# A change to a kernel

A Trainium2 kernel in Tile for eight cores. Each change is traced through the code before it is run; then its result is given, and at the end why.

## The inputs

From the reference program:

~~~python
D_MODEL = 2048
BATCH = 1
SEQ = 512
DEPTH = 1
CHUNK = 64
Q_BLOCK = 2 * CHUNK
MIX_WIDTH = D_MODEL
ATTN_WIDTH = MIX_WIDTH // 2
ATTN_HEADS = 8
ATTN_HEAD_DIM = ATTN_WIDTH // ATTN_HEADS
LRU_WIDTH = MIX_WIDTH - ATTN_WIDTH
LRU_BLOCKS = 8
LRU_BLOCK_DIM = LRU_WIDTH // LRU_BLOCKS
CONV_WIDTH = 4
LRU_C = 8.0
OFF_Q = 0
OFF_K = OFF_Q + ATTN_WIDTH
OFF_V = OFF_K + ATTN_WIDTH
OFF_F = OFF_V + ATTN_WIDTH
OFF_LX = OFF_F + ATTN_HEADS
OFF_LY = OFF_LX + LRU_WIDTH
IN_COLS = OFF_LY + LRU_WIDTH
PEER_HEADS = 8
PEER_N_KEYS = 128
PEER_N_EXPERTS = PEER_N_KEYS * PEER_N_KEYS
PEER_QUERY_DIM = 256
PEER_HALF = PEER_QUERY_DIM // 2
PEER_TOPK = 16
PEER_TOKEN_BLOCK = 128
N_ADA = 6
EPS = 1e-6
kernel_name = 'hymba_fox_rglru_peer_adaln'
_drawn_inputs = setup_float32
def setup_float32(seed: int = 0) -> dict:
    key = jax.random.key(0)
    ks = jax.random.split(key, 26)
    f32 = jnp.float32
    L, D = DEPTH, D_MODEL
    def nrm(k, shape, scale):
        return jax.random.normal(k, shape, f32) * scale
    a0 = jax.random.uniform(ks[12], (L, LRU_WIDTH), f32, 0.9, 0.999) ** (1.0 / LRU_C)
    return {
        'x': nrm(ks[0], (BATCH, SEQ, D), 1.0),
        'c': nrm(ks[1], (BATCH, D), 1.0),
        'w_ada': nrm(ks[2], (L, D, N_ADA * D), 0.5 * D ** -0.5),
        'b_ada': nrm(ks[3], (L, N_ADA * D), 0.01),
        'g_mix': 1.0 + nrm(ks[4], (L, D), 0.05),
        'w_in': nrm(ks[5], (L, D, IN_COLS), D ** -0.5),
        'b_f': jax.random.uniform(ks[6], (L, ATTN_HEADS), f32, 1.0, 4.0),
        'conv_w': nrm(ks[7], (L, CONV_WIDTH, LRU_WIDTH), CONV_WIDTH ** -0.5),
        'conv_b': nrm(ks[8], (L, LRU_WIDTH), 0.01),
        'lru_w_a': nrm(ks[9], (L, LRU_BLOCKS, LRU_BLOCK_DIM, LRU_BLOCK_DIM), LRU_BLOCK_DIM ** -0.5),
        'lru_b_a': nrm(ks[10], (L, LRU_WIDTH), 0.01),
        'lru_w_x': nrm(ks[11], (L, LRU_BLOCKS, LRU_BLOCK_DIM, LRU_BLOCK_DIM), LRU_BLOCK_DIM ** -0.5),
        'lru_b_x': nrm(ks[13], (L, LRU_WIDTH), 0.01),
        'lru_lambda': jnp.log(a0) - jnp.log1p(-a0),
        'g_attn_out': 1.0 + nrm(ks[14], (L, ATTN_WIDTH), 0.05),
        'g_lru_out': 1.0 + nrm(ks[15], (L, LRU_WIDTH), 0.05),
        'w_out': nrm(ks[16], (L, MIX_WIDTH, D), MIX_WIDTH ** -0.5),
        'g_ffn': 1.0 + nrm(ks[17], (L, D), 0.05),
        'peer_w_q': nrm(ks[18], (L, D, PEER_HEADS * PEER_QUERY_DIM), D ** -0.5),
        'peer_k1': nrm(ks[19], (L, PEER_HEADS, PEER_N_KEYS, PEER_HALF), PEER_HALF ** -0.5),
        'peer_k2': nrm(ks[20], (L, PEER_HEADS, PEER_N_KEYS, PEER_HALF), PEER_HALF ** -0.5),
        'peer_u': nrm(ks[21], (L, PEER_N_EXPERTS, D), D ** -0.5),
        'peer_v': nrm(ks[22], (L, PEER_N_EXPERTS, D), 1.0),
        'g_final': 1.0 + nrm(ks[23], (D,), 0.05),
    }
def setup_float32(seed=0):
    import zlib
    import numpy as np
    out = dict(_drawn_inputs(seed))
    spreads = {}
    factors = {'conv_b': 3.893,
     'lru_b_a': 39.652,
     'lru_b_x': 8.0,
     'g_attn_out': 2.847,
     'g_lru_out': 2.672}
    for name, (base, spread) in spreads.items():
        noise = np.random.default_rng([zlib.crc32(name.encode()), seed]).standard_normal(out[name].shape)
        drawn = base * np.exp(spread * noise) if base else spread * noise
        out[name] = __import__('jax').numpy.asarray(drawn.astype(out[name].dtype))
    for name, factor in factors.items():
        out[name] = (out[name] * factor).astype(out[name].dtype)
    return out
def setup_inputs():
    return {k: jnp.asarray(v).astype(jnp.bfloat16) for k, v in setup_float32(0).items()}
~~~

## The kernel

This version passes the check below. Parts that the changes do not touch are left out, as marked.

~~~python
import numpy as np
import concourse.bass as bass
import concourse.tile as tile
from concourse import mybir
F32 = mybir.dt.float32
BF = mybir.dt.bfloat16
U32 = mybir.dt.uint32
ALU = mybir.AluOpType
ACT = mybir.ActivationFunctionType
AX = mybir.AxisListType
GROUPS = [list(range(8))]
A8 = ("core_a", "core_b", "hbm")
EPS = 1e-6
# ... lines 14 to 53 left out
def kernel(tc, ins, outs):
    nc = tc.nc
    x, c, w_ada, b_ada = ins["x"], ins["c"], ins["w_ada"], ins["b_ada"]
    out = outs[0]
    V, S, G, P = nc.vector, nc.scalar, nc.gpsimd, nc.tensor
    pid = nc.partition_id()
# ... lines 60 to 63 left out
    with ExitStack() as es:
        cp = es.enter_context(tc.sbuf_pool(name="const", bufs=1))
        blk = es.enter_context(tc.sbuf_pool(name="blk", bufs=13))
        big = es.enter_context(tc.sbuf_pool(name="big", bufs=1))
        es2 = ExitStack()
        wk = es2.enter_context(tc.sbuf_pool(name="wk", bufs=2))
        tf = es2.enter_context(tc.sbuf_pool(name="tf", bufs=11))
        th = es2.enter_context(tc.sbuf_pool(name="th", bufs=11))
        ps = es.enter_context(tc.psum_pool(name="ps", bufs=8))
        def bank(shape=(128, 512), dt=F32):
            t = ps.tile(list(shape), dt, tag="b", name="pb")
            return t
        def blkt(shape, dt=BF):
            return blk.tile(shape, dt, tag="blk", name="blk")
        cf = cp.tile([128, 512], F32, name="cf")
        cb = cp.tile([128, 576], BF, name="cb")
# ... lines 80 to 85 stand in the diff
        onesb, trib, allb = cb[:, 288:320], cb[:, 320:448], cb[:, 448:576]
        wada_v = w_ada[0, :, :].rearrange("(k p) (j d) -> p k j d", p=128, j=6)
        def load_ada(j):
            t0 = blkt([128, 8, 256])
            t1 = blkt([128, 8, 256])
            for h, t in ((0, t0), (1, t1)):
                nc.sync.dma_start(out=t[:], in_=wada_v[:, 8 * h:8 * h + 8, j, bass.ds(pid * 256, 256)])
            return t0, t1
        def load_x(i):
            t = blkt([128, 2048])
            nc.sync.dma_start(out=t[:], in_=x[0, 128 * i:128 * i + 128, :])
            xt.append(t)
        xt = []
        ada = {}
# ... lines 100 to 111 stand in the diff
        win = big.tile([128, 16, 641], BF, name="win", tag="S1")
        w_in = ins["w_in"][0, :, :].rearrange("(k p) n -> p k n", p=128)
        def load_win(o, d, n):
            nc.sync.dma_start(out=win[:, :, d:d + n], in_=w_in[:, :, bass.ds(pid * n + o, n)])
        load_win(3080, 256, 128)
        def colload(name, src, n=1):
            t = cp.tile([128, n], BF, name=name + "_b")
            with nc.allow_non_contiguous_dma("small"):
                nc.sync.dma_start(out=t[:], in_=src)
            f = cp.tile([128, n], F32, name=name)
            G.tensor_copy(f[:], t[:])
            return f
        def vec(n):
            return ins[n][0, :].rearrange("(p o) -> p o", o=1)
        lam = colload("lam", vec("lru_lambda"))
        cw = colload("cw", ins["conv_w"][0, :, :].rearrange("i c -> c i"), 4)
# ... lines 128 to 130 left out
        lwa = cp.tile([128, 128], BF, name="lwa")
        nc.sync.dma_start(out=lwa[:], in_=ins["lru_w_a"][0, 0, :, :])
        lwx = cp.tile([128, 128], BF, name="lwx")
        nc.sync.dma_start(out=lwx[:], in_=ins["lru_w_x"][0, 0, :, :])
# ... lines 135 to 138 left out
        bf8 = cp.tile([1, 1], BF, name="bf8")
        nc.sync.dma_start(out=bf8[:], in_=ins["b_f"][0:1, bass.ds(pid, 1)])
        bf8f = cp.tile([1, 1], F32, name="bf8f")
        G.tensor_copy(bf8f[:], bf8[:])
        load_win(0, 0, 128)
        load_win(1024, 128, 128)
        gat = colload("gat", vec("g_attn_out"))
# ... lines 146 to 152 stand in the diff
            src = ins["peer_u"][0, 128 * e:128 * e + 128, :]
            if e in PEU:
                nc.sync.dma_start(out=R[:, e % 4, :], in_=src)
                return
            for a in range(4):
                nc.sync.dma_start(out=R[32 * a:32 * a + 32, e % 4, :].rearrange("p (g f) -> p g f", g=4),
                                  in_=src[:, 512 * a:512 * a + 512].rearrange("(g i) f -> i g f", g=4))
# ... lines 160 to 163 left out
        def permute(e, q):
            S.copy(block(e)[:, 4 * q:4 * q + 4, :].rearrange("p m (r j) -> p m r j", r=8),
                   R[:, e % 4, :].rearrange("p (r m j) -> p m r j", r=8, m=16)[:, 4 * q:4 * q + 4])
            if q == 3:
                load_u(e + 4)
        def transpose_q(e, q):
            pb = bank([128, 512], BF)
            for k in range(4):
                P.transpose(pb[:, 128 * k:128 * k + 128], uT[e][:, 4 * q + k, :], identb)
            S.copy(uT[e][:, 4 * q:4 * q + 4, :].rearrange("p k e -> p (k e)"), pb[:])
        def transpose_u(e):
            for q in range(4):
                permute(e, q)
                if q:
                    transpose_q(e, q - 1)
            transpose_q(e, 3)
        fills = [(e, g) for e in range(16) if e not in PEU for g in range(4)]
        def fill(n):
            for _ in range(n):
                e, g = fills.pop(0)
                V.transpose(block(e)[:, :, 32 * g:32 * g + 32],
# ... lines 185 to 192 stand in the diff
        for h in range(2):
            nc.sync.dma_start(out=wo[h][:], in_=ins["w_out"][0, :, :].rearrange("(k p) n -> p k n", p=128)[:, 8 * h:8 * h + 8, :])
        for e in range(4):
            load_u(e)
        xs = big.tile([128, 4, 256], BF, name="xs")
        nc.sync.dma_start(out=xs[:], in_=x[0, :, :].rearrange("(i p) d -> p i d", p=128)[:, :, bass.ds(pid * 256, 256)])
        wq = [R[:, 4 + h, :].rearrange("p (k n) -> p k n", k=8) for h in range(2)]
        for h in range(2):
            for r in range(8):
                nc.sync.dma_start(out=wq[h][16 * r:16 * r + 16], in_=ins["peer_w_q"][0, :, :].rearrange("(r m j) n -> r j m n", r=8, m=16)[r, :, 8 * h:8 * h + 8, :])
        kks = cp.tile([128, 2, 128], BF, name="kks")
        nc.sync.dma_start(out=kks[:, 0, :], in_=ins["peer_k1"][0, 0, :, :])
        nc.sync.dma_start(out=kks[:, 1, :], in_=ins["peer_k2"][0, 0, :, :])
        selt = cp.tile([128, 4, 64], BF, name="selt")
        nc.sync.dma_start(out=selt[:], in_=band_d[bass.ds(448 - pid * 64, 512), :].rearrange("(i p) t -> p i t", p=128))
        gfr = cp.tile([128, 512], BF, name="gfr")
        for q in range(4):
            nc.sync.dma_start(out=gfr[32 * q:32 * q + 32, :], in_=ins["g_final"][512 * q:512 * q + 512].rearrange("(o f) -> o f", o=1).to_broadcast([32, 512]))
        ms = tc.manual_schedule(engines={mybir.EngineType.PE, mybir.EngineType.Activation, mybir.EngineType.DVE})
        ms.__enter__()
        eps_c = cp.tile([128, 1], F32, name="eps_c")
        V.memset(eps_c[:], EPS)
        def rsqrt_mean(dst, src, n):
            S.activation(dst, src, ACT.Ln, scale=1.0 / n, bias=eps_c[:])
            S.activation(dst, dst, ACT.Exp, scale=-0.5)
# ... lines 218 to 222 left out
        def spread(out, hl, i, rhs, start=True, stop=True):
            for b in range(2):
                P.matmul(out, lhsT=hl[:, b, i:i + 1].to_broadcast([128, 128]), rhs=rhs,
                         start=start and b == 0, stop=stop and b == 1)
        def allgather(dst, src, pat="R p f -> S p R f"):
            with tc.collective(replica_groups=GROUPS, shared_outs=[dst], sems=1) as cc:
                (rc,) = cc.sems
                inc = cc.remote_dma_broadcast_einops(dst, src, remote_sem=rc, repeat=pat)
                cc.wait_inc(rc, inc, acquire=[dst])
        def alltoall(dst, src, pat):
            with tc.collective(replica_groups=GROUPS, shared_outs=[dst], sems=1) as cc:
                (rc,) = cc.sems
                inc = cc.remote_dma_broadcast_einops(dst, src, remote_sem=rc, rearrange=pat)
# ... lines 236 to 241 stand in the diff
        V.tensor_copy(scf[:], pc0[:])
        S.activation(sct[:], scf[:], ACT.Tanh, scale=0.5)
        V.tensor_scalar(sct[:], sct[:], 1.0, 0.5, ALU.add, ALU.mult)
        V.tensor_mul(scb[:], sct[:], scf[:])
        S.preload_act_table_set("natural_log_exp_and_others")
        def mod_mm(j):
            pm = bank([1, 256])
# ... lines 249 to 282 stand in the diff
                for k in range(8):
# ... lines 284 to 303 stand in the diff
        S.activation(sp[:, 0:1], sp[:, 0:1], ACT.Ln, bias=1.0)
        V.tensor_scalar(sp[:, 1:2], lam[:], -1.0, 0.0, ALU.mult, ALU.max)
        V.tensor_add(sp[:, 0:1], sp[:, 0:1], sp[:, 1:2])
        V.tensor_scalar(sp[:, 2:3], sp[:, 0:1], 4.0, None, ALU.mult)
        V.tensor_scalar(sp[:, 3:4], sp[:, 0:1], -4.0, None, ALU.mult)
        hb = cp.tile([128, 2], F32, name="hb")
        V.tensor_scalar(hb[:, 0:1], lba[:], 0.5, None, ALU.mult)
        V.tensor_scalar(hb[:, 1:2], lbx[:], 0.5, None, ALU.mult)
        def proj(d):
            pb = bank()
            for k in range(16):
                P.matmul(pb[:], lhsT=win[:, k, d:d + 128], rhs=ht[k], start=(k == 0), stop=(k == 15))
# ... lines 316 to 320 left out
        msg = big.tile([128, 2, 520], BF, name="msg")
# ... lines 322 to 324 left out
        V.tensor_scalar(xc[:], lx[:], cw[:, 3:4], cbv[:], ALU.mult, ALU.add)
        for s in range(1, 4):
            V.scalar_tensor_tensor(xc[:, s:512], lx[:, 0:512 - s], cw[:, 3 - s:4 - s], xc[:, s:512], ALU.mult, ALU.add)
# ... lines 328 to 331 left out
        pr_ = bank()
        P.matmul(pr_[:], lhsT=lwa[:], rhs=xcb[:], start=True, stop=True)
        pi_ = bank()
        P.matmul(pi_[:], lhsT=lwx[:], rhs=xcb[:], start=True, stop=True)
        thr, thi, tz = ftile("thr"), ftile("thi"), ftile("tz")
        S.activation(thr[:], pr_[:], ACT.Tanh, scale=0.5, bias=hb[:, 0:1])
        S.activation(tz[:], thr[:], ACT.Tanh, scale=sp[:, 2:3], bias=sp[:, 2:3])
        S.activation(thi[:], pi_[:], ACT.Tanh, scale=0.5, bias=hb[:, 1:2])
        S.preload_act_table_set("natural_log_exp_and_others")
        aa = ftile("aa")
        S.activation(aa[:], thr[:], ACT.Exp, scale=sp[:, 3:4], bias=sp[:, 3:4])
        V.scalar_tensor_tensor(thi[:], thi[:], 1.0, xc[:], ALU.add, ALU.mult)
        V.tensor_mul(thr[:], aa[:], aa[:])
        V.scalar_tensor_tensor(tz[:], thr[:], 1.0, tz[:], ALU.add, ALU.mult)
        V.tensor_scalar(tz[:], tz[:], 1e-30, None, ALU.max)
        S.activation(tz[:], tz[:], ACT.Ln)
        S.activation(tz[:], tz[:], ACT.Exp, scale=0.5)
        bfb = bank([128, 1])
        P.matmul(bfb[:], lhsT=onesf[0:1, :], rhs=bf8f[:], start=True, stop=True)
        bfc = cp.tile([128, 1], F32, name="bfc")
        V.tensor_copy(bfc[:], bfb[:])
        vn = th.tile([128, 4, 128], BF, name="vn", tag="h")
        fc = wk.tile([128, 4], F32, name="fc", bufs=1)
        for i in range(4):
            pb = bank([128, 129])
            for k in range(16):
                P.matmul(pb[:], lhsT=htt[:, k, 128 * i:128 * i + 128], rhs=win[:, k, 512:641], start=(k == 0), stop=(k == 15))
            S.copy(vn[:, i, :], pb[:, 0:128])
            V.tensor_scalar(fc[:, i:i + 1], pb[:, 128:129], bfc[:], None, ALU.add)
# ... lines 361 to 368 left out
        nls = wk.tile([128, 3], F32, name="nls", bufs=1)
# ... lines 370 to 374 left out
        V.scalar_tensor_tensor(tz[:], tz[:], 0.5, thi[:], ALU.mult, ALU.mult)
        hh = ftile("hh")
        V.tensor_tensor_scan(hh[:], aa[:], tz[:], 0.0, ALU.mult, ALU.add)
        V.tensor_mul(hh[:], hh[:], gl[:])
        sql = htile("sql")
        V.tensor_scalar(msg[:, :, 256:512], hh[:].rearrange("p (u t) -> p u t", u=2), glr[:], None, ALU.mult)
# ... lines 381 to 383 left out
        S.activation(sql[:], hh[:], ACT.Square)
        pcum = bank()
# ... lines 386 to 397 left out
        for i in range(4):
            n = 128 * (i + 1)
            pb = bank()
            P.matmul(pb[:, 0:n], lhsT=qT[:, 128 * i:n], rhs=kT[:, 0:n], start=True, stop=True)
            pl.append(pb)
        prb = []
        def softmax_a(i):
# ... lines 405 to 410 left out
            mx = wk.tile([128, 4], F32, name="mx", bufs=4)
            V.reduce_max(mx[:, 0:1], lg[:, 0:n], axis=AX.X)
            V.tensor_scalar(mx[:, 1:2], mx[:, 0:1], -1.0, None, ALU.mult)
            pr = ftile("pr")
            S.activation(pr[:, 0:n], lg[:, 0:n], ACT.Exp, bias=mx[:, 1:2], accum_out=mx[:, 2:3])
            return pr, mx
        def softmax_b(i, pr, mx):
            n = 128 * (i + 1)
            V.reciprocal(mx[:, 3:4], mx[:, 2:3])
            p = htile("prb")
            V.tensor_scalar(p[:, 0:n], pr[:, 0:n], mx[:, 3:4], None, ALU.mult)
            pt = bank([128, 512], BF)
            for j in range(i + 1):
# ... lines 424 to 430 stand in the diff
            for i in (2 * u, 2 * u + 1):
                for j in range(i + 1):
                    P.matmul(po[:, 128 * (i % 2):128 * (i % 2) + 128], lhsT=vn[:, j, :], rhs=PT[j][:, 128 * i:128 * i + 128],
                             start=(j == 0), stop=(j == i))
            V.tensor_scalar(msg[:, u, 0:256], po[:], gat[:], None, ALU.mult)
            sqa = th.tile([128, 256], BF, name="sqa", tag="h")
            S.activation(sqa[:], po[:], ACT.Square)
            pst = bank([128, 4])
            for i in range(2):
                P.matmul(pst[:, 2 + i:3 + i], lhsT=sql[:, 256 * u + 128 * i:256 * u + 128 * i + 128], rhs=onesb[:, 0:1], start=True, stop=True)
            for i in range(2):
                P.matmul(pst[:, i:i + 1], lhsT=sqa[:, 128 * i:128 * i + 128], rhs=onesb[:, 0:1], start=True, stop=True)
# ... lines 443 to 453 stand in the diff
        s2 = softmax_a(2)
# ... lines 455 to 471 stand in the diff
            for i in range(4):
                P.transpose(pb[:, 128 * i:128 * i + 128], xs[:, i, 128 * h:128 * h + 128], identb)
            S.copy(xsT[:, h, :], pb[:])
# ... lines 475 to 481 stand in the diff
        sqx = wk.tile([128, 2, 512], BF, name="sqx", bufs=1)
        zr = big.tile([128, 2, 16, 258], BF, name="zr", tag="S2")
        g2 = cp.tile([8, 256], F32, name="g2")
        def halves(ap):
            return ap.rearrange("p (a t) -> p a t", a=2)
        def wout_stats(u):
            st = wk.tile([128, 4], F32, name="st")
            V.tensor_reduce(st[:], mrg[:, u, :, 512:520].rearrange("p r (t s) -> p s r t", t=2), axis=AX.XY, op=ALU.add)
            rsm = wk.tile([128, 4], F32, name="rsm")
            rsqrt_mean(rsm[:], st[:], 1024)
            return rsm
        def wout_hilo(rsm):
            return hilo(rsm[:], 4, "rsh")
        def wout_mm(u, h):
            pp = bank([128, 2, 256])
            for a in range(2):
                for r in range(8):
                    P.matmul(pp[:, a, :], lhsT=wo[a][:, r, 128 * h:128 * h + 128], rhs=mrg[:, u, r, 256 * a:256 * a + 256],
                             start=(r == 0), stop=(r == 7))
            return pp
        def wout_scale(u, rsh):
            pb = bank([128, 4, 128])
            for i in range(4):
                spread(pb[:, i, :], rsh, i, identb)
            S.copy(mid[:, 2 + u, :], pb[:].rearrange("p a t -> p (a t)"))
        def wout_post(u, h, pp):
            rsb = halves(mid[:, 2 + u, :])
            x1T = halves(mid[:, u, :])
            t = halves(mid[:, 4 + h, :])
            V.scalar_tensor_tensor(t, pp[:], gcol[:, h:h + 1], rsb, ALU.mult, ALU.mult)
            V.tensor_add(t[:, 0, :], t[:, 0, :], xsT[:, h, 256 * u:256 * u + 256])
            V.tensor_add(x1T[:, h, :], t[:, 0, :], t[:, 1, :])
            S.activation(sqx[:, h, 256 * u:256 * u + 256], x1T[:, h, :], ACT.Square)
            V.tensor_scalar(msg2[:, u, h, 0:256], x1T[:, h, :], gcol[:, 2 + h:3 + h], None, ALU.mult)
        def wout_sums(u):
            ps2 = bank([128, 2])
            for i in range(2):
                for h in range(2):
                    P.matmul(ps2[:, i:i + 1], lhsT=sqx[:, h, 256 * u + 128 * i:256 * u + 128 * i + 128], rhs=onesb[:, 0:1],
# ... lines 521 to 523 left out
        def wout_tail(u, post):
            n = 257 if u == 0 else 256
            with tc.collective(replica_groups=GROUPS, shared_outs=[zst[:, u], zr[:, u]], sems=2) as cc:
                ra, rb = cc.sems
                inc = 0
                for h in range(2):
                    if h:
                        post()
                        wout_sums(u)
                        ia = cc.remote_dma_broadcast_einops(zst[:, u], mst[:, u], remote_sem=ra, repeat="R p f -> S p R f")
                    for a in range(8):
                        inc += cc.remote_dma_broadcast_einops(zr[:, u, 8 * h + a, 0:n], msg2[16 * a:16 * a + 16, u, h, 0:n],
# ... lines 536 to 568 stand in the diff
        kkT = cp.tile([128, 2, 128], BF, name="kkT")
        pkk = bank([128, 2, 128], BF)
        for h in range(2):
            P.transpose(pkk[:, h, :], kks[:, h, :], identb)
        S.copy(kkT[:], pkk[:])
        gbias = cp.tile([128, 16], F32, name="gbias")
        qbias = cp.tile([128, 2], F32, name="qbias")
        rs2b = wk.tile([128, 2, 256], BF, name="rs2b", bufs=1)
        def x1_rows(u):
            for i in range(2):
                pb = bank([128, 256])
                for h in range(2):
                    P.transpose(pb[:, 128 * h:128 * h + 128], mid[:, u, 256 * h + 128 * i:256 * h + 128 * i + 128], identf)
# ... lines 582 to 584 left out
        qq = wk.tile([128, 2, 512], BF, name="qq", bufs=1)
        scs = []
        def h2_stats(u):
            st2 = wk.tile([128, 2], F32, name="st2")
            V.tensor_reduce(st2[:], zst[:, u].rearrange("p r (t s) -> p s r t", t=2), axis=AX.XY, op=ALU.add)
            rs2 = wk.tile([128, 2], F32, name="rs2")
            rsqrt_mean(rs2[:], st2[:], 2048)
# ... lines 592 to 594 left out
        def h2_scale(u, rs2h):
            prs = bank([128, 256])
            for i in range(2):
                spread(prs[:, 128 * i:128 * i + 128], rs2h, i, identb)
            S.copy(rs2b[:, u, :], prs[:])
        def h2_apply(u):
            for g in range(4):
                zg = zr[:, u, 4 * g:4 * g + 4, 0:256]
                V.tensor_tensor(zg, zg, rs2b[:, u, :].unsqueeze(1).to_broadcast([128, 4, 256]), ALU.mult)
        def queries_mm(u, hook=None):
            n = 257 - u
            pq = [bank([128, n]) for _ in range(2)]
            for k in range(16):
                for h in range(2):
                    P.matmul(pq[h][:], lhsT=wq[k // 8][:, k % 8, 128 * h:128 * h + 128], rhs=h2v(k, u), start=(k == 0), stop=(k == 15))
# ... lines 610 to 612 left out
        def queries_out(u, pq):
            for h in range(2):
                if u == 0:
                    V.tensor_copy(qbias[:, h:h + 1], pq[h][:, 256:257])
                V.tensor_scalar(qq[:, h, 256 * u:256 * u + 256], pq[h][:, 0:256], qbias[:, h:h + 1], None, ALU.add)
        def keys(u):
            for i in (2 * u, 2 * u + 1):
                pb = bank([128, 2, 128])
                for h in range(2):
                    P.matmul(pb[:, h, :], lhsT=qq[:, h, 128 * i:128 * i + 128], rhs=kkT[:, h, :], start=True, stop=True)
                sc = wk.tile([128, 2, 128], F32, name="sc", bufs=4)
                S.copy(sc[:], pb[:])
                scs.append(sc)
        gta = big.tile([128, 16, 512], BF, name="gta", tag="S3")
        def score_mm(e, u):
            pb = bank([128, 257 - u])
            for k in range(16):
                P.matmul(pb[:], lhsT=uT[e][:, k, :], rhs=h2v(k, u), start=(k == 0), stop=(k == 15))
            return pb
        def score_act(e, u, pb):
            if u == 0:
                S.copy(gbias[:, e:e + 1], pb[:, 256:257])
            S.activation(gta[:, e, 256 * u:256 * u + 256], pb[:, 0:256], ACT.Gelu_apprx_tanh, bias=gbias[:, e:e + 1])
        def score(e, u):
            score_act(e, u, score_mm(e, u))
        iotai = iotab[:, 0:16]
        v16 = wk.tile([128, 4, 2, 16], F32, name="v16", bufs=1)
        i16 = wk.tile([128, 4, 2, 16], U32, name="i16", bufs=1)
        vs = wk.tile([128, 4, 16], F32, name="vs", bufs=1)
        ic = wk.tile([128, 4, 16], U32, name="ic", bufs=1)
        info = wk.tile([128, 3, 64], BF, name="info", bufs=1)
        nms = wk.tile([128, 4, 4], F32, name="nms", bufs=1)
# ... lines 645 to 657 stand in the diff
            cdf = cd[:].rearrange("p a b -> p (a b)")
            tc2 = wk.tile([128, 256], F32, name="tc2", bufs=1)
            V.max(vs[:, i, 0:8], cdf)
            V.max_index(ic[:, i, 0:8], vs[:, i, 0:8], cdf)
            V.match_replace(tc2[:], vs[:, i, 0:8], cdf, -3.0e38)
            V.max(vs[:, i, 8:16], tc2[:])
            V.max_index(ic[:, i, 8:16], vs[:, i, 8:16], tc2[:])
            V.tensor_scalar(nms[:, i, 0:1], vs[:, i, 0:1], -1.0, None, ALU.mult)
            ifl = wk.tile([128, 2, 16], BF, name="ifl")
            V.tensor_copy(ifl[:], i16[:, i])
            au = wk.tile([128, 2, 16], U32, name="au")
            V.tensor_scalar(au[:, 0, :], ic[:, i, :], 4, None, ALU.logical_shift_right)
            V.tensor_scalar(au[:, 1, :], ic[:, i, :], 15, None, ALU.bitwise_and)
            af = wk.tile([128, 2, 16], BF, name="af")
            V.tensor_copy(af[:], au[:])
            oh = wk.tile([128, 2, 16, 16], BF, name="oh")
            for h in range(2):
                for k8 in range(2):
                    V.tensor_tensor(oh[:, h, :, 8 * k8:8 * k8 + 8], iotae[:, 0:16, :],
                                    af[:, h, 8 * k8:8 * k8 + 8].unsqueeze(1).to_broadcast([128, 16, 8]), ALU.is_equal)
            ohs[i] = oh
            (G if i else V).tensor_tensor(oh[:], oh[:], ifl[:].unsqueeze(3).to_broadcast([128, 2, 16, 16]), ALU.mult)
        def topk_b(i):
            sf = wk.tile([128, 2, 16], F32, name="sf")
            V.tensor_reduce(sf[:], ohs[i][:].rearrange("p h a k -> p h k a"), axis=AX.X, op=ALU.add)
            V.tensor_copy(info[:, 0:2, 16 * i:16 * i + 16], sf[:])
        def topk_softmax():
            ew = wk.tile([128, 4, 16], F32, name="ew", bufs=1)
            for i in range(4):
                S.activation(ew[:, i, :], vs[:, i, :], ACT.Exp, bias=nms[:, i, 0:1], accum_out=nms[:, i, 1:2])
            V.reciprocal(nms[:, :, 2:3], nms[:, :, 1:2])
            V.tensor_tensor(info[:, 2, :].rearrange("p (i k) -> p i k", i=4), ew[:], nms[:, :, 2:3].to_broadcast([128, 4, 16]), ALU.mult)
        iotae = wk.tile([128, 128, 8], BF, name="iotae", bufs=1)
        x1r = wk.tile([128, 4, 256], BF, name="x1r", bufs=1)
        r0 = h2_stats(0)
# ... lines 693 to 699 stand in the diff
        fill(1)
        r1 = h2_hilo(r1)
        pq0 = queries_mm(0, lambda: h2_scale(1, r1))
        h2_apply(1)
        queries_out(0, pq0)
        pb0 = score_mm(0, 0)
        keys(0)
# ... lines 707 to 713 stand in the diff
        x1_rows(0)
        x1_rows(1)
        with tc.collective(replica_groups=GROUPS, shared_outs=[x1r[:], g2[:]], sems=2) as cc:
            ra, rg = cc.sems
            ia = cc.remote_dma_broadcast_einops(x1r[:].rearrange("p i f -> p (i f)"), x1n[:].rearrange("p i f -> p (i f)"),
                                                remote_sem=ra, rearrange="R (S p) f -> S (R p) f")
            ig = cc.remote_dma_broadcast_einops(g2[:], m2[:], remote_sem=rg, repeat="R p f -> S (R p) f")
            cc.wait_inc(ra, ia, acquire=[x1r[:]])
            cc.wait_inc(rg, ig, acquire=[g2[:]])
        W1 = big.tile([128, 10240], BF, name="W1", tag="S1")
# ... lines 724 to 727 left out
        ga2h = cp.tile([8, 256], BF, name="ga2h")
        G.tensor_copy(ga2h[:], g2[:])
        ga2b = big.tile([128, 2048], BF, name="ga2b")
        def ga2_bcast():
            for q in range(4):
                pb = bank()
                for h in range(2):
                    P.matmul(pb[:, 256 * h:256 * h + 256], lhsT=identb[0:8, 2 * q + h:2 * q + h + 1].to_broadcast([8, 128]), rhs=ga2h[:], start=True, stop=True)
                S.copy(ga2b[:, 512 * q:512 * q + 512], pb[:])
        inr = big.tile([128, 8, 192], BF, name="inr")
        def send_info():
            allgather(inr[:], info[:].rearrange("p a b -> p (a b)"))
        tT = []
        wsend = W1[:, 0:8192].rearrange("p (i t) -> p i t", t=64)
        inq = big.tile([128, 12, 8, 16], BF, name="inq")
        def own_tokens():
            V.tensor_copy(inq[:], inr[:].rearrange("p r (a k) -> p a r k", k=16))
            for a in range(3):
                pb = bank([128, 64])
# ... lines 747 to 800 stand in the diff
        for e0, e1 in ((0, 12), (12, 16)):
            for r in range(8):
                gs = gta[:, e0:e1, 64 * r:64 * r + 64]
                V.tensor_tensor(gs, gs, wrc[:, r, e0:e1, :], ALU.mult)
        vt = []
        for e in range(16):
            if e < 13:
                t = blkt([128, 2048])[:]
            elif e < 15:
                t = R[:, e - 9, :]
            else:
                t = wk.tile([128, 2048], BF, name="v15", bufs=1)[:]
            nc.sync.dma_start(out=t, in_=ins["peer_v"][0, 128 * e:128 * e + 128, :])
            vt.append(t)
        pcr = W1[:, 0:8192].rearrange("p (u f) -> p u f", u=4)
        def expert_out(i, w, hook=None):
            py = [bank() for _ in range(2)]
# ... lines 818 to 822 left out
            def mm(e, q):
                P.matmul(py[q][:], lhsT=gta[:, e, 128 * i:128 * i + 128], rhs=vt[e][:, c0 + 512 * q:c0 + 512 * q + 512],
                         start=(e == 0), stop=(e == 15))
            def send(a, b):
                alltoall(pcr[:, 2 + i % 2, a:b], pcr[:, i % 2, a:b], "R (S p) f -> S (R p) f")
# ... lines 828 to 845 left out
        def finish_a(i):
            ry = pcr[:, 2 + i % 2, :]
            pf = bank()
            for q in range(4):
                P.matmul(pf[32 * q:32 * q + 32, :], lhsT=sela, rhs=ry[:, 512 * q:512 * q + 512], start=True, stop=True,
                         tile_position=(0, 32 * q))
            xx = wk.tile([128, 512], F32, name="xx", bufs=1)
            jk = wk.tile([128, 512], BF, name="jk", bufs=1)
# ... lines 854 to 891 left out
~~~

## The check

Each version is built for the chip and then run in the instruction-level simulator with its race detector on. The run must end, and the outputs must be finite and agree with the reference within bounds. A version can fail by a data race, a semaphore race, a deadlock, NaN or inf, wrong values, a read of memory that it has not written, or a refusal by the build. The simulator fills memory that was never written with NaN and refuses most reads of bytes that still belong to an earlier tile. Tile gives a tile its slot at its first write; tiles of one tag take their slots in the order in which the code first writes them, while other ready work may be reordered; a deadlock over slots is found when the kernel is built. The race detector takes semaphore waits and drains, with what follows from them, as order. Queue order serves between TensorE's matmuls and transposes, except in the row-tile case below; on another engine it does not order a compute instruction's write after an earlier compute instruction's read, whatever the distance. It also counts as data races, when nothing orders them, two engines on one PSUM bank and 32-partition quadrant, reads included; two matmuls from different row tiles of one tiling mode into one bank and quadrant; and two Pool instructions in which different Q7 cores both read or both write the same 16 partitions, the cores being counted from each operand's start partition. A wait on an engine's compute instruction covers its earlier compute instructions. Most reads of SBUF or PSUM bytes last written under another tensor's name are refused, padding included.

## Change 1, to the kernel above

~~~diff
--- before.py
+++ after.py
@@ -80,6 +80,13 @@
         c_r = cp.tile([16, 128], BF, name="c_r")
         nc.sync.dma_start(out=c_r[:], in_=c[0, :].rearrange("(k p) -> k p", p=128))
         nc.sync.dma_start(out=cb[:], in_=cb_d[:, :])
+        vr = cp.tile([16, 128], BF, name="vr")
+        for h in range(2):
+            nc.sync.dma_start(out=vr[6 * h:6 * h + 6, :],
+                              in_=b_ada[0, :].rearrange("(j d) -> j d", j=6)[:, bass.ds(pid * 256 + 128 * h, 128)])
+        for n, name in ((12, "g_mix"), (14, "g_ffn")):
+            for h in range(2):
+                nc.sync.dma_start(out=vr[n + h:n + h + 1, :], in_=ins[name][0:1, bass.ds(pid * 256 + 128 * h, 128)])
         identf, onesf = cf[:, 0:128], cf[:, 128:256]
         maskf, bsf = cf[:, 256:384], cf[:, 384:512]
         identb, iotab, sela = cb[:, 0:128], cb[:, 128:256], cb[:, 256:288]
@@ -100,12 +107,8 @@
         ada[1] = load_ada(1)
         load_x(0)
         ada[0] = load_ada(0)
-        brow = cp.tile([1, 6, 256], BF, name="brow")
-        nc.sync.dma_start(
-            out=brow[:],
-            in_=b_ada[0:1, :].rearrange("o (j d) -> o j d", j=6)[:, :, bass.ds(pid * 256, 256)])
-        gmixr = cp.tile([1, 256], BF, name="gmixr")
-        nc.sync.dma_start(out=gmixr[:], in_=ins["g_mix"][0:1, bass.ds(pid * 256, 256)])
+        brow = cp.tile([1, 256], BF, name="brow")
+        nc.sync.dma_start(out=brow[:], in_=b_ada[0:1, bass.ds(pid * 256 + 5 * 2048, 256)])
         for i in range(1, 4):
             load_x(i)
         nc.sync.dma_start(out=cf[:], in_=cf_d[:, :])
@@ -146,7 +149,7 @@
         glr = colload("glr", vec("g_lru_out"))
         R = big.tile([128, 6, 2048], BF, name="R")
         uT = {}
-        PEU = (1, 5, 7, 8)
+        PEU = (1, 4, 5, 6, 7)
         def load_u(e):
             if e >= 16:
                 return
@@ -185,8 +188,6 @@
                             R[:, e % 4, 512 * g:512 * g + 512].rearrange("p (r m j) -> p m r j", r=2, m=16))
                 if g == 3:
                     load_u(e + 4)
-        gffnr = cp.tile([1, 256], BF, name="gffnr")
-        nc.sync.dma_start(out=gffnr[:], in_=ins["g_ffn"][0:1, bass.ds(pid * 256, 256)])
         for j in (2, 4, 3, 5):
             ada[j] = load_ada(j)
         wo = [blkt([128, 8, 256]) for _ in range(2)]
@@ -236,6 +237,9 @@
                 cc.wait_inc(rc, inc, acquire=[dst])
         pc0 = bank([128, 16], BF)
         P.transpose(pc0[:], c_r[:], identb[0:16, 0:16])
+        pvr = bank([128, 16], BF)
+        P.transpose(pvr[:], vr[:], identb[0:16, 0:16])
+        bcol = cp.tile([128, 16], F32, name="bcol")
         scf = cp.tile([128, 16], F32, name="scf")
         sct = cp.tile([128, 16], F32, name="sct")
         scb = cp.tile([128, 16], BF, name="scb")
@@ -249,34 +253,38 @@
             for k in range(16):
                 P.matmul(pm[:], lhsT=scb[:, k:k + 1], rhs=ada[j][k // 8][:, k % 8, :], start=(k == 0), stop=(k == 15))
             return pm
+        def mod_col(j):
+            pm = bank([128, 2])
+            for h in range(2):
+                for k in range(16):
+                    P.matmul(pm[:, h:h + 1], lhsT=ada[j][k // 8][:, k % 8, 128 * h:128 * h + 128], rhs=scb[:, k:k + 1],
+                             start=(k == 0), stop=(k == 15))
+            return pm
+        def mod_shift(dst, pm, j):
+            V.tensor_tensor(dst, pm[:], bcol[:, j:12:6], ALU.add)
         def mod_scale(dst, pm, j, g):
-            r = wk.tile([1, 256], F32, name="modrow")
-            V.tensor_tensor(r[:], pm[:], brow[:, j, :], ALU.add)
-            V.scalar_tensor_tensor(dst, r[:], 1.0, g, ALU.add, ALU.mult)
-        def to_cols(g, j, name):
-            pb = bank([128, 2, 8])
-            for h in range(2):
-                P.matmul(pb[:, h, :], lhsT=g[:, 256 * j + 128 * h:256 * j + 128 * h + 128], rhs=identf[0:8, 0:8],
-                         start=True, stop=True)
-            t = cp.tile([128, 16], F32, name=name)
-            V.tensor_copy(t[:].rearrange("p (r h) -> p h r", h=2), pb[:])
-            return t
-        m1 = cp.tile([1, 512], F32, name="m1")
-        mod_scale(m1[:, 0:256], mod_mm(1), 1, gmixr[:])
-        pm0 = mod_mm(0)
-        V.tensor_tensor(m1[:, 256:512], pm0[:], brow[:, 0, :], ALU.add)
-        g1 = cp.tile([8, 512], F32, name="g1")
-        allgather(g1[:], m1[:], "R p f -> S (R p) f")
-        ssx = cp.tile([128, 4], F32, name="ssx")
+            mod_shift(dst, pm, j)
+            V.scalar_tensor_tensor(dst, dst, 1.0, bcol[:, g:g + 2], ALU.add, ALU.mult)
+        m1 = cp.tile([128, 4], F32, name="m1")
+        V.tensor_copy(bcol[:], pvr[:])
+        mod_scale(m1[:, 0:2], mod_col(1), 1, 12)
+        mod_shift(m1[:, 2:4], mod_col(0), 0)
+        g1 = cp.tile([128, 8, 4], F32, name="g1")
+        allgather(g1[:], m1[:])
+        ssx = cp.tile([128, 4, 2], F32, name="ssx")
         rsx = cp.tile([128, 4], F32, name="rsx")
         htt = big.tile([128, 16, 512], BF, name="htt", tag="S2")
         ht = [htt[:, k, :] for k in range(16)]
         def x_stat(i):
             junk = big.tile([128, 2048], BF, name="junk", tag="S3")
-            r = rsx[:, i:i + 1]
-            S.activation(junk[:], xt[i][:], ACT.Square, accum_out=ssx[:, i:i + 1])
-            rsqrt_mean(r, ssx[:, i:i + 1], 2048)
-            V.tensor_scalar(xt[i][:], xt[i][:], r, None, ALU.mult)
+            r, c = rsx[:, i:i + 1], 1408
+            S.activation(junk[:, 0:c], xt[i][:, 0:c], ACT.Square, accum_out=ssx[:, i, 0:1])
+            V.scalar_tensor_tensor(junk[:, c:], xt[i][:, c:], 1.0, xt[i][:, c:], ALU.mult, ALU.mult, accum_out=ssx[:, i, 1:2])
+            V.tensor_scalar(ssx[:, i, 1:2], ssx[:, i, 1:2], 1.0 / 2048, EPS, ALU.mult, ALU.add)
+            S.activation(r, ssx[:, i, 0:1], ACT.Ln, scale=1.0 / 2048, bias=ssx[:, i, 1:2])
+            S.activation(r, r, ACT.Exp, scale=-0.5)
+        def x_scale(i):
+            V.tensor_scalar(xt[i][:], xt[i][:], rsx[:, i:i + 1], None, ALU.mult)
         def x_tr(i, engines):
             for h in range(2):
                 pb = bank([128, 8, 128], BF)
@@ -284,20 +292,23 @@
                     P.transpose(pb[:, k, :], xt[i][:, 1024 * h + 128 * k:1024 * h + 128 * k + 128], identb)
                 (V.tensor_copy if engines[h] == "V" else S.copy)(htt[:, 8 * h:8 * h + 8, 128 * i:128 * i + 128], pb[:])
         x_stat(0)
+        x_scale(0)
         x_stat(1)
+        x_scale(1)
         x_tr(0, "VV")
         x_stat(2)
-        x_tr(1, "VV")
+        x_scale(2)
+        x_tr(1, "VA")
         x_stat(3)
         x_tr(2, "AV")
-        G1 = to_cols(g1, 0, "G1c")
-        sh1 = to_cols(g1, 1, "sh1c")
+        x_scale(3)
         x_tr(3, "AV")
         for k in range(16):
+            ga, gb = g1[:, k // 2, k % 2:k % 2 + 1], g1[:, k // 2, 2 + k % 2:3 + k % 2]
             if k % 3 == 2:
-                S.activation(ht[k], ht[k], ACT.Identity, scale=G1[:, k:k + 1], bias=sh1[:, k:k + 1])
+                S.activation(ht[k], ht[k], ACT.Identity, scale=ga, bias=gb)
             else:
-                V.tensor_scalar(ht[k], ht[k], G1[:, k:k + 1], sh1[:, k:k + 1], ALU.mult, ALU.add)
+                V.tensor_scalar(ht[k], ht[k], ga, gb, ALU.mult, ALU.add)
         sp = cp.tile([128, 4], F32, name="sp")
         S.activation(sp[:, 0:1], lam[:], ACT.Abs)
         S.activation(sp[:, 0:1], sp[:, 0:1], ACT.Exp, scale=-1.0)
@@ -424,7 +435,6 @@
                 P.transpose(pt[:, 128 * j:128 * j + 128], p[:, 128 * j:128 * j + 128], identb)
             for j in range(i + 1):
                 S.copy(PT[j][:, 128 * i:128 * i + 128], pt[:, 128 * j:128 * j + 128])
-        mga = cp.tile([1, 768], F32, name="mga")
         mrg = big.tile([128, 2, 8, 520], BF, name="mrg", tag="S3")
         def merge(u):
             po = bank([128, 256])
@@ -443,11 +453,12 @@
             V.tensor_copy(msg[:, u, 512:516], pst[:])
             V.tensor_sub(msg[:, u, 516:520], pst[:], msg[:, u, 512:516])
             allgather(mrg[:, u], msg[:, u])
+        msg2 = big.tile([128, 2, 2, 258], BF, name="msg2")
         m2 = cp.tile([1, 256], F32, name="m2")
         gcol = cp.tile([128, 6], F32, name="gcol")
         s0 = softmax_a(0)
         s1 = softmax_a(1)
-        pm2 = mod_mm(2)
+        pm2 = mod_col(2)
         softmax_b(0, *s0)
         softmax_b(1, *s1)
         merge(0)
@@ -455,17 +466,18 @@
         permute(1, 0)
         permute(1, 1)
         s3 = softmax_a(3)
+        mod_shift(gcol[:, 0:2], pm2, 2)
         fill(1)
-        pm4 = mod_mm(4)
+        pm4 = mod_col(4)
         transpose_q(1, 0)
         transpose_q(1, 1)
-        pm3 = mod_mm(3)
         softmax_b(2, *s2)
-        V.tensor_tensor(mga[:, 0:256], pm2[:], brow[:, 2, :], ALU.add)
+        pm3 = mod_col(3)
         softmax_b(3, *s3)
-        mod_scale(mga[:, 256:512], pm4, 4, gffnr[:])
+        mod_scale(gcol[:, 2:4], pm4, 4, 14)
+        mod_shift(gcol[:, 4:6], pm3, 3)
         merge(1)
-        V.tensor_tensor(mga[:, 512:768], pm3[:], brow[:, 3, :], ALU.add)
+        V.tensor_copy(msg2[:, 0, :, 256:257], gcol[:, 4:6].unsqueeze(2))
         xsT = big.tile([128, 2, 512], BF, name="xsT")
         for h in range(2):
             pb = bank([128, 512], BF)
@@ -475,7 +487,6 @@
         es2.close()
         wk = es.enter_context(tc.sbuf_pool(name="wk2", bufs=2, reuse_waits="tile"))
         mid = big.tile([128, 10, 512], F32, name="mid", tag="S1")
-        msg2 = big.tile([128, 2, 2, 258], BF, name="msg2")
         mst = wk.tile([128, 2, 4], BF, name="mst", bufs=1)
         zst = wk.tile([128, 2, 8, 4], BF, name="zst", bufs=1)
         x1n = big.tile([128, 4, 256], BF, name="x1n")
@@ -536,33 +547,25 @@
                                                               remote_sem=rb, repeat="R p f -> S (R p) f")
                 cc.wait_inc(ra, ia, acquire=[zst[:, u]])
                 cc.wait_inc(rb, inc, acquire=[zr[:, u]])
-        def mod_cols(a, b):
-            pgc = bank([128, 6])
-            for j in range(a, b):
-                P.matmul(pgc[:, j:j + 1], lhsT=mga[:, 128 * j:128 * j + 128], rhs=onesf[0:1, 0:1], start=True, stop=True)
-            V.tensor_copy(gcol[:, a:b], pgc[:, a:b])
         rs0 = wout_stats(0)
-        fill(1)
+        ppa = wout_mm(0, 0)
         rsh0 = wout_hilo(rs0)
-        mod_cols(0, 6)
-        V.tensor_copy(msg2[:, 0, :, 256:257], gcol[:, 4:6].unsqueeze(2))
-        ppa = wout_mm(0, 0)
         wout_scale(0, rsh0)
         ppb = wout_mm(0, 1)
         fill(2)
         wout_post(0, 0, ppa)
+        wout_tail(0, lambda: wout_post(0, 1, ppb))
+        rs1 = wout_stats(1)
+        ppa = wout_mm(1, 0)
+        fill(1)
+        rsh1 = wout_hilo(rs1)
+        wout_scale(1, rsh1)
+        ppb = wout_mm(1, 1)
         permute(1, 2)
         permute(1, 3)
         transpose_q(1, 2)
         transpose_q(1, 3)
-        wout_tail(0, lambda: wout_post(0, 1, ppb))
-        rs1 = wout_stats(1)
         fill(1)
-        rsh1 = wout_hilo(rs1)
-        ppa = wout_mm(1, 0)
-        wout_scale(1, rsh1)
-        ppb = wout_mm(1, 1)
-        fill(2)
         wout_post(1, 0, ppa)
         pm5 = mod_mm(5)
         wout_tail(1, lambda: wout_post(1, 1, ppb))
@@ -645,13 +648,14 @@
         ohs = {}
         def topk_a(i):
             sc = scs[i]
-            for h in range(2):
-                tm = wk.tile([128, 128], F32, name="tm", bufs=1)
-                V.max(v16[:, i, h, 0:8], sc[:, h, :])
-                V.max_index(i16[:, i, h, 0:8], v16[:, i, h, 0:8], sc[:, h, :])
-                V.match_replace(tm[:], v16[:, i, h, 0:8], sc[:, h, :], -3.0e38)
-                V.max(v16[:, i, h, 8:16], tm[:])
-                V.max_index(i16[:, i, h, 8:16], v16[:, i, h, 8:16], tm[:])
+            tm = wk.tile([128, 2, 128], F32, name="tm", bufs=1)
+            for f in (lambda h: V.max(v16[:, i, h, 0:8], sc[:, h, :]),
+                      lambda h: V.max_index(i16[:, i, h, 0:8], v16[:, i, h, 0:8], sc[:, h, :]),
+                      lambda h: V.match_replace(tm[:, h, :], v16[:, i, h, 0:8], sc[:, h, :], -3.0e38),
+                      lambda h: V.max(v16[:, i, h, 8:16], tm[:, h, :]),
+                      lambda h: V.max_index(i16[:, i, h, 8:16], v16[:, i, h, 8:16], tm[:, h, :])):
+                for h in range(2):
+                    f(h)
             cd = wk.tile([128, 16, 16], F32, name="cd", bufs=1)
             V.tensor_tensor(cd[:], v16[:, i, 0, :].unsqueeze(2).to_broadcast([128, 16, 16]),
                             v16[:, i, 1, :].unsqueeze(1).to_broadcast([128, 16, 16]), ALU.add)
@@ -693,7 +697,7 @@
         fill(1)
         r0 = h2_hilo(r0)
         h2_scale(0, r0)
-        V.tensor_tensor(m2[:], pm5[:], brow[:, 5, :], ALU.add)
+        V.tensor_tensor(m2[:], pm5[:], brow[:], ALU.add)
         h2_apply(0)
         fill(1)
         r1 = h2_stats(1)
@@ -707,7 +711,7 @@
         score_act(0, 0, pb0)
         pq1 = queries_mm(1)
         V.tensor_copy(iotae[:], iotab.unsqueeze(2).to_broadcast([128, 128, 8]))
-        fill(1)
+        fill(12 - (44 - len(fills)))
         topk_a(0)
         queries_out(1, pq1)
         score(0, 1)
@@ -747,54 +751,53 @@
                 for i in range(4):
                     P.matmul(pb[:], lhsT=inq[:, 4 * a + i, :, :].rearrange("p r k -> p (r k)"), rhs=selt[:, i, :],
                              start=(i == 0), stop=(i == 3))
-                t = wk.tile([128, 64], BF, name=f"tT{a}", bufs=1)
+                t = wk.tile([128, 64], F32 if a else BF, name=f"tT{a}", bufs=1)
                 V.tensor_copy(t[:], pb[:])
                 tT.append(t)
         def weights(t8):
-            o2 = wk.tile([128, 128, 8], BF, name="o2", bufs=2)
+            o2 = wk.tile([128, 8, 128], BF, name="o2", bufs=2)
             o1 = wk.tile([128, 128, 8], BF, name="o1", bufs=2)
-            tb = [tT[a][:, 8 * t8:8 * t8 + 8].unsqueeze(1).to_broadcast([128, 128, 8]) for a in range(3)]
-            V.tensor_tensor(o1[:], iotae[:], tb[0], ALU.is_equal)
-            V.tensor_tensor(o2[:], iotae[:], tb[1], ALU.is_equal)
-            V.tensor_tensor(o2[:], o2[:], tb[2], ALU.mult)
+            V.tensor_tensor(o1[:], iotae[:], tT[0][:, 8 * t8:8 * t8 + 8].unsqueeze(1).to_broadcast([128, 128, 8]), ALU.is_equal)
+            for u in range(8):
+                t = 8 * t8 + u
+                V.tensor_scalar(o2[:, u, :], iotab, tT[1][:, t:t + 1], tT[2][:, t:t + 1], ALU.is_equal, ALU.mult)
             for g in range(2):
                 pb = bank([128, 4, 128])
                 for u in range(4):
-                    P.matmul(pb[:, u, :], lhsT=o2[:, :, 4 * g + u], rhs=o1[:, :, 4 * g + u], start=True, stop=True)
+                    P.matmul(pb[:, u, :], lhsT=o2[:, 4 * g + u, :], rhs=o1[:, :, 4 * g + u], start=True, stop=True)
                 t4 = 2 * t8 + g
                 S.copy(wsend[:, :, 4 * t4:4 * t4 + 4], pb[:].rearrange("p t i -> p i t"))
         if True:
             for e in range(1, 16):
                 if e == 1:
+                    topk_a(1)
                     topk_b(0)
-                    fill(5)
-                    topk_a(1)
                 if e == 2:
                     keys(1)
-                    fill(1)
+                    topk_a(2)
                     topk_b(1)
-                    topk_a(2)
-                if e in (3, 5, 6):
-                    transpose_u({3: 5, 5: 7, 6: 8}[e])
-                if e == 4:
-                    fill(4)
+                    topk_a(3)
                     topk_b(2)
-                    topk_a(3)
                     fill(1)
                     topk_b(3)
                     topk_softmax()
                     send_info()
-                if e == 6:
-                    fill(7)
-                if e == 9:
+                    fill(3)
+                if e in (3, 4):
+                    fill(4)
+                if 1 <= e <= 4:
+                    transpose_u(e + 3)
+                if e == 8:
                     own_tokens()
+                if 9 <= e < 13:
+                    for t8 in range(2 * (e - 9), 2 * (e - 8)):
+                        weights(t8)
+                    fill(min(6, len(fills)))
+                if e == 13:
                     ga2_bcast()
-                if 10 <= e < 14:
-                    for t8 in range(2 * (e - 10), 2 * (e - 9)):
-                        weights(t8)
-                    fill(min(4 + e // 11, len(fills)))
                 score(e, 0)
                 score(e, 1)
+        assert not fills
         wrc = R[:, 0:4, :].rearrange("p a (b i t) -> p (a b) i t", b=2, i=16)
         alltoall(R[:, 0:4, :].rearrange("p a (b f) -> p (a b) f", b=2), wsend.rearrange("p (s i) t -> p s (i t)", s=8),
                  "R p S f -> S p R f")
~~~

### Trace

1. The hunks, in order.
 - (80) New `vr` [16,128] BF, six DMAs.
 - (100) `brow` shrinks to [1,256]; `gmixr` goes.
 - (146) `PEU` becomes (1,4,5,6,7).
 - (185) `gffnr` goes.
 - (236) `pvr` transpose and `bcol` [128,16].
 - (249) `mod_col`, `mod_shift`, new `mod_scale`; `to_cols` goes; `m1` [128,4], `g1` [128,8,4]; squares split over ACT and DVE.
 - (284) `x_scale` placement; `g1` read directly.
 - (424-475) `mga` goes, `msg2` is created earlier, `gcol` is written straight from PSUM.
 - (536) `mod_cols` goes; fills and permutes move.
 - (645) `topk_a` interleaves halves; `tm` doubles.
 - (693, 707) `brow[:]`; a computed fill count.
 - (747) `o2` is [128,8,128], `tT[1]` and `tT[2]` F32; the expert loop is reordered.

2. Is every byte of `vr` written? For h=0 rows 0-5, h=1 rows 6-11, then 12,13 from `g_mix` and 14,15 from `g_ffn`. All 16 rows are covered. The transpose makes `bcol` column 6h+j the bias of modulation j, half h. `bcol[:, j:12:6]` gives (1,7) for j=1, (0,6) for j=0, (4,10) for j=4. The `g` slices 12:14 and 14:16 match. The BF transpose writes 16 unit-step elements, an even run, as the PSUM page demands. `V.tensor_copy(bcol[:], pvr[:])` stands before the first `mod_scale`.

3. Does `mod_col` lose a sum? Both halves share a bank, and h=1's start clears the has_written bits. By then h=0 has run k=0..15 in program order, and the PSUM page says only bits are cleared, not data. Nothing accumulates into column 0 afterwards. The product is [128 columns of d] by `scb` [128,1], so d lies on partitions, matching `bcol`. One PSUM input per Vector instruction is kept: `pm` alone.

4. The gather: `g1` [128,8,4] from [128,4] with "S p R f", the same form as `mrg[:, u]` from `msg[:, u]`. For k=0, `ga` is core 0 column 0 and `gb` column 2; k=7 takes core 3, half 1, columns 1 and 3, and 256·3+128=896=128·7; k=15 takes core 7, half 1. Indices agree, and `acquire=[dst]` precedes the reads.

5. `x_stat`: ACT squares 0..1407, DVE squares 1408..2047, into separate columns of `ssx`. DVE turns its part into sum/2048+EPS, and ACT's `Ln` takes it as bias with scale 1/2048: the log of the mean plus EPS, then exp(-0.5·). Both stream inputs start at partition 0, so the two-quadrant hang condition is not met. The local `c` hides the input only inside the function.
 What does `accum_out` do on `scalar_tensor_tensor`? The intended meaning is a sum. The Trainium skill does not say which fold this instruction uses, and no printed line uses it elsewhere. This stays as a residual risk.

6. `junk` shares tag S3 with one slot. `junk` of i=1 is first written by ACT after both accesses of i=0; the DVE square of i=0 depends only on `xt[0]` and its slot. No cycle. `x_scale(i)` stands after `x_stat(i)` and before `x_tr(i)` for every i, including `x_scale(3)` between `x_tr(2)` and `x_tr(3)`.

7. `gcol`: columns 0:2 come from j=2, 2:4 from j=4 scaled by `g_ffn`, 4:6 from j=3, which are the columns `wout_post` and the `msg2` copy take. All are written before `wout_post`. Banks: `pm2` is now freed after `softmax_a(3)`; `pm4` and `pm3` are freed before `merge(1)` on DVE. From `pm4` the order is two transposes, pt, `pm3`, pt, po, pst: eight banks, and DVE frees `pm4` before it needs anything from merge's PE work. `msg2` sends columns 0:257 for u=0 and 0:256 for u=1; column 256 of u=0 is written, column 257 is not sent.

8. Space: the const pool loses `g1` and `m1` rows of 2048 bytes each, `mga` 3072, most of `brow`, `gmixr`, `gffnr`; it gains under 600. `msg2` is 2064 bytes, moved earlier in `big`. `tm` adds 512, `tT` 256. The balance before `es2.close()` falls.

9. Do the fills meet loaded data? There are 11 blocks outside `PEU`, so 44 items: e=0 is 1-4, 2 is 5-8, 3 is 9-12, 8 is 13-16, 9 is 17-20, and so on to 15 at 41-44. `fill(12 - (44 - len(fills)))` ends at 12 used, from 8 on the printed calls. Blocks 4, 6, 7 are then requested by fills of 0, 2, 3, and 5 by `permute(1, 3)`.
 At e=1 `transpose_u(4)` requests 8. At e=2 `fill(3)` gives 15, and `transpose_u(5)` requests 9.

10. Correction to step 9: the unchanged `fill(1)` before `topk_b(3)` also runs at e=2, so e=2 uses four, 13-16, finishing block 8 and requesting 12. At e=3 items 17-20 are block 9, loaded since e=2; `transpose_u(6)` requests 10. At e=4 items 21-24 are block 10; `transpose_u(7)` requests 11. Twenty remain: e=9, 10, 11 take six each and e=12 takes two. Block 11 (25-28) finishes at e=9, 12 (29-32) at e=10, 13 (33-36) at e=10, 14 and 15 by e=12. `assert not fills` holds. Each score finds its block ready: 4 to 7 are transposed at e=1..4.

11. Slots of `blk` (13): at the `fill(1)` after `permute(1, 1)` the live tiles are ada 4, 3, 5 (six) and `wo` (two), plus blocks 1 and 0, ten. At e=4 blocks 4-10 live, with earlier ones freed by scores; at e=12 about four. No wait closes a cycle. The body of `block` is left out.

12. `topk`: `oh` has two slots. `topk_a(2)` needs `oh` 0, freed by `topk_b(0)` at e=1; `topk_a(3)` needs `oh` 1, freed by `topk_b(1)` just before. `keys(1)` supplies `scs[2]` and `scs[3]` before use. The lambdas run at once with the current `h`, each half in its own `tm` plane.

13. `weights`: the two pointer scalars are both F32, so they share a dtype, as the Vector page requires of a pair. `iotab` is 0..127 along free, so `o2[p,u,key]` is the old value transposed in the free axes, and `lhsT=o2[:, 4 * g + u, :]` follows. e=9..12 gives t8 0..7; `own_tokens` at e=8 comes first, and `send_info` at e=2 before that. `brow[:]` holds offset 5·2048, the j=5 bias for `m2`.

14. Weighing: orders, slots, counts and indices close. The riskiest new access is the refill of R by blocks 8 to 11 now triggered by `permute`; it is closed by `if q == 3: load_u(e + 4)` with `transpose_u(e + 3)` one trip ahead of the fills. The accumulator fold of step 5 is the remaining doubt, with wrong values as its likely shape. The forecast is a pass.

Verdict before the run: it passes the check (chance of passing: 82 in 100).

### Result

The version passed the check.

## Why change 1 passed

A near version read memory that it had not written, or went out of bounds:

~~~text
concourse.bass_interp.WorkerFailure: Worker process crashed during simulation: 1 (exit code 1), 2 (exit code 1), 3 (exit code 1), 4 (exit code 1), 5 (exit code 1), 6 (exit code 1), 7 (exit code 1)
Worker 1 raised ValueError: vr_127: access pattern [[256, 6], [1, 256]] at element offset 0, with 2-byte elements, spans bytes [0, 512) of each partition, counted from the tensor's first byte there, but the tensor's bytes there are [0, 256). On trn2 a run past the end does not wrap into the next partition: it lands on whatever is allocated after the tensor in the same one. Keep the access inside the tensor, or allocate one tensor that covers the whole range
[cut]
~~~

From that version to this one:

~~~diff
--- before.py
+++ after.py
@@ -82,8 +82,10 @@
         nc.sync.dma_start(out=cb[:], in_=cb_d[:, :])
         vr = cp.tile([16, 128], BF, name="vr")
-        nc.sync.dma_start(out=vr[0:12, :].rearrange("(j h) p -> j h p", j=6),
-                          in_=b_ada[0, :].rearrange("(j d) -> j d", j=6)[:, bass.ds(pid * 256, 256)].rearrange("j (h p) -> j h p", h=2))
+        for h in range(2):
+            nc.sync.dma_start(out=vr[6 * h:6 * h + 6, :],
+                              in_=b_ada[0, :].rearrange("(j d) -> j d", j=6)[:, bass.ds(pid * 256 + 128 * h, 128)])
         for n, name in ((12, "g_mix"), (14, "g_ffn")):
-            nc.sync.dma_start(out=vr[n:n + 2, :], in_=ins[name][0, bass.ds(pid * 256, 256)].rearrange("(h p) -> h p", h=2))
+            for h in range(2):
+                nc.sync.dma_start(out=vr[n + h:n + h + 1, :], in_=ins[name][0:1, bass.ds(pid * 256 + 128 * h, 128)])
         identf, onesf = cf[:, 0:128], cf[:, 128:256]
         maskf, bsf = cf[:, 256:384], cf[:, 384:512]
@@ -260,5 +262,5 @@
             return pm
         def mod_shift(dst, pm, j):
-            V.tensor_tensor(dst, pm[:], bcol[:, 2 * j:2 * j + 2], ALU.add)
+            V.tensor_tensor(dst, pm[:], bcol[:, j:12:6], ALU.add)
         def mod_scale(dst, pm, j, g):
             mod_shift(dst, pm, j)
@@ -781,5 +783,7 @@
                     topk_softmax()
                     send_info()
-                    fill(8)
+                    fill(3)
+                if e in (3, 4):
+                    fill(4)
                 if 1 <= e <= 4:
                     transpose_u(e + 3)
~~~

The most fragile place is the load of `vr`. Each destination is a plain row range: `vr[6 * h:6 * h + 6, :]` twice, then two single-row loads each for `g_mix` and `g_ffn`. A partition's row is 128 BF elements, 256 bytes, so every access stays inside it.

The near version viewed `vr[0:12, :]` as `"(j h) p -> j h p"`. The message gives `[[256, 6], [1, 256]]`: 256 elements, 512 bytes, against the tensor's 256. Half h=1 was meant for the next partition. The deciding rule is in the message, the SBUF page and the DMA page: partitions come from dim 0 alone, and a run past the row's end stays in the same partition. The DMA page measured mis-addressing of this kind on trn2.

The split stores bias j, half h in row 6h+j instead of 2j+h, so `bcol[:, j:12:6]` had to follow; j=5 would read columns 5 and 11.

The third hunk removes a likely second fault (not run). Twelve fills plus one plus `fill(8)` makes 21 at e=2, so items 17 to 20, block 9, would read R before `transpose_u(5)` requests it. Now e=2 ends at 16, and `fill(4)` at e=3 takes block 9.

The trace in hindsight. The forecast was right. Step 2 came nearest: it closed the row coverage and the `bcol` columns, but counted rows without testing the destination's access pattern against dim 0, the near version's fault. Step 10 closed the fill order correctly.

Step 9, "`fill(3)` gives 15", is false: the earlier `fill(1)` makes it 16, as step 10 corrects. Step 14, "one trip ahead of the fills", holds for blocks 8, 9 and 10; block 11 is requested at e=4 and filled at e=9, five trips.

Step 11 noted the left-out body of `block`; step 13's content of `iotab` rests on unprinted constants. The pass settles step 5's `accum_out` doubt for the simulator only.

To carry over. When a DMA fills an SBUF tile through a rearranged view, check that only dim 0 steps partitions and that the later dims stay inside one row. If the rows are then laid out anew, recompute the index of every reader.
